# A change to a kernel

A Trainium2 kernel in raw Bass. Each change is traced through the code before it is run; then its result is given, and at the end why.

## The inputs

From the reference program:

~~~python
D_MODEL = 1024
BATCH = 1
SEQ = 256
DEPTH = 1
GRID_W = 64
CTX_LEN = 256
HEAD_DIM = 64
N_Q_HEADS = 8
N_KV_HEADS = 2
Q_GROUP = N_Q_HEADS // N_KV_HEADS
ATT_Q_W = N_Q_HEADS * HEAD_DIM
ATT_KV_W = N_KV_HEADS * HEAD_DIM
Q_BLOCK = 128
ROPE_THETA = 10000.0
ROPE_AXIS_DIM = HEAD_DIM // 2
HY_W = D_MODEL // 4
HY_ORDER = 2
HY_SHORT = 3
HY_BANDS = 16
HY_EMB = 2 * HY_BANDS + 1
HY_FFN = 64
HY_DECAY_TARGET = 1e-2
HY_DECAY_SHORT_PCT = 0.3
HY_DECAY_LONG_PCT = 1.5
FN_GROUPS = 4
FN_GROUP_W = D_MODEL // 16
FN_W = FN_GROUPS * FN_GROUP_W
MIX_W = ATT_Q_W + HY_W + FN_W
N_BRANCH = 3
OFF_Q = 0
OFF_K = OFF_Q + ATT_Q_W
OFF_V = OFF_K + ATT_KV_W
OFF_HY = OFF_V + ATT_KV_W
OFF_FN = OFF_HY + (HY_ORDER + 1) * HY_W
OFF_GATE = OFF_FN + FN_W
IN_W = OFF_GATE + N_BRANCH * D_MODEL
N_EXPERTS = 16
EXPERT_FF = 2 * D_MODEL
CAPACITY_FACTOR = 2
EPS = 1e-6
DEPTH_2 = 2
RWKV_WIDTH = D_MODEL // 4
RWKV_HEADS = RWKV_WIDTH // HEAD_DIM
RWKV_DECAY_LORA = 64
RWKV_ICLR_LORA = 64
MLA_V = 64
def setup_inputs(seed=0):
    out = dict(first_inputs(seed))
    for name, value in second_inputs(seed + 1).items():
        if name != "x":
            out[name + "_2"] = value
    return out
def setup_inputs(seed=0):
    import zlib
    import numpy as np
    out = dict(_drawn_inputs(seed))
    spreads = {}
    factors = {'ctx': 3.986,
     'norm1_g': 5.975,
     'norm2_g': 6.934,
     'q_gain': 8.0,
     'k_gain': 8.0,
     'hy_short_b': 7.852,
     'hy_f_b1': 6.227,
     'hy_f_b2': 5.088,
     'hy_f_freq': 8.0,
     'rwkv_w_up_2': 8.0,
     'rwkv_a_up_2': 3.103,
     'rwkv_k_k_2': 5.522,
     'rwkv_k_a_2': 5.595,
     'rwkv_ln_g_2': 8.0,
     'rwkv_ln_b_2': 8.0,
     'mla_q_norm_g_2': 8.0,
     'mla_kv_norm_g_2': 8.0,
     'ret_gn_g_2': 7.663}
    for name, (base, spread) in spreads.items():
        noise = np.random.default_rng([zlib.crc32(name.encode()), seed]).standard_normal(out[name].shape)
        drawn = base * np.exp(spread * noise) if base else spread * noise
        out[name] = jnp.asarray(drawn.astype(out[name].dtype))
    for name, factor in factors.items():
        out[name] = (out[name] * factor).astype(out[name].dtype)
    return out
~~~

## The kernel

This version passes the check below. Parts that the changes do not touch are left out, as marked.

~~~python
from contextlib import ExitStack
import numpy as np
import concourse.bass as bass
from concourse import mybir
P = 128
D = 1024
KD = D // P
T = 256
NT = T // P
HEAD = 64
E = 16
CAP = 2 * T // E
FF_E = 2 * D
KE = FF_E // P
D_FF = 2816
KF = D_FF // P
# ... lines 17 to 21 left out
RING_COLS = 24576
# ... lines 23 to 27 left out
MUL, ADD, SUB, MAX = ALU.mult, ALU.add, ALU.subtract, ALU.max
def shape_tables():
# ... lines 30 to 32 left out
    ident = np.eye(P)
# ... lines 34 to 112 left out
def blocks(w, n_order="kn"):
    *lead, k, n = w.shape
    w = w.reshape(*lead, k // P, P, n // P, P)
    nl = len(lead)
    w = w.transpose(*range(nl), nl + 1, nl + 2, nl, nl + 3)
    return w.reshape(*lead, P, (n // P) * (k // P) * P)
def panels(w, blk):
    *lead, k, n = w.shape
# ... lines 121 to 132 stand in the diff
        v = np.concatenate([v, v])
    return v.reshape(-1, P).T
def interleave(a, b):
    *lead, k, n = a.shape
    return np.stack([a.reshape(*lead, k, n // P, P), b.reshape(*lead, k, n // P, P)], -2).reshape(*lead, k, 2 * n)
# ... lines 138 to 143 left out
def fields(widths):
    at, out = 0, {}
# ... lines 146 to 149 left out
def host_layout(i):
    def pad(a):
        return np.concatenate([a, np.zeros((P - a.shape[0],) + a.shape[1:], a.dtype)], 0)
    rows = lambda a: a.reshape(-1, P, a.shape[-1]).transpose(1, 0, 2).reshape(P, -1)
    o = {}
    o["x"], o["ctx"] = i["x"][0], i["ctx"][0]
# ... lines 156 to 162 stand in the diff
    up = np.stack([i["w_gate"][0].reshape(E, KD, P, FF_E), i["w_up"][0].reshape(E, KD, P, FF_E)], 3)
    down = i["w_down"][0].reshape(E, 4, 4, P, D).transpose(0, 2, 3, 1, 4)
    o["w_expert"] = np.concatenate([up.reshape(E, KD, P, 4 * D), down.reshape(E, 4, P, 4 * D)], 1)
    o["vec1"] = np.concatenate([
        column(i["c"]), column(i["c_ctx"]), column(i["b_mod"]), column(i["norm1_g"]), column(i["norm2_g"]),
        column(i["q_gain"]), column(i["k_gain"]), column(i["hy_short_w"]), column(i["hy_short_b"]),
        column(i["hy_f_b1"]), column(i["hy_f_b2"]), column(i["hy_f_freq"]), column(i["hy_bias"]),
        column(i["final_g"]), column(i["c_2"]), column(i["final_norm_g_2"])], 1)
# ... lines 171 to 181 stand in the diff
    o["w_in_2"] = panels(np.concatenate([wi[..., :kpe], wi[..., kpe + 32:], wi[..., kpe:kpe + 32], gap,
                                         np.zeros(wi.shape[:2] + (P,), wi.dtype)], 2), 16)
    o["w_out_2"] = panels(i["w_out_2"], 16)
    o["vec2"] = np.stack([np.concatenate([
# ... lines 186 to 194 left out
class Stage:
    count = 0
    def __init__(self, nc, name):
        Stage.count += 1
        self.nc, self.name = nc, f"{name}_{Stage.count}"
# ... lines 200 to 202 left out
    def sb(self, name, shape, dt=F32):
        return self.stack.enter_context(self.nc.sbuf_tensor(f"{self.name}_{name}", shape, dt))[:]
    def sem(self, name):
        self.sems.append(self.stack.enter_context(self.nc.semaphore(f"{self.name}_{name}")))
        return self.sems[-1]
    def block(self):
        return self.nc.Block()
    def __exit__(self, kind, value, trace):
        if kind is None and self.sems:
            with self.nc.Block() as block:
                @block.gpsimd
                def _(pool):
                    for s in self.sems:
                        pool.sem_clear(s)
        self.stack.close()
class Chain:
    def __init__(self, eng, sem):
        self.eng, self.sem, self.n = eng, sem, 0
    def __call__(self, ins):
        self.n += 1
        ins.then_inc(self.sem, 1)
        self.eng.wait_ge(self.sem, self.n)
def over(eng, n):
    return eng.Fori(0, n) if n > 1 else ExitStack()
def stream(nc, st, ring, src, turns, slots, blk, mm, act=None, dve=None, act_wait=()):
    loaded = [st.sem(f"loaded{u}") for u in range(slots)]
    panel_done = st.sem("panel_done")
    act_done = st.sem("act_done")
    bank_free = st.sem("bank_free")
    cols = blk * P
    slot = [ring[:, u * cols:(u + 1) * cols] for u in range(slots)]
    with st.block() as block:
        @block.sync
        def _(sp):
            for u in range(slots):
                sp.dma_start(slot[u], src[u]).then_inc(loaded[u], 16)
# ... lines 239 to 274 left out
def norm_modulate(nc, c, ps, groups):
    with Stage(nc, "norm") as st:
        w = T * len(groups)
        sq = st.sb("sq", [P, KD, w])
        root = st.sb("root", [P, w])
        rstd = st.sb("rstd", [P, w])
        squared, summed, rooted, inverted, scaled = (
            st.sem(n) for n in ("squared", "summed", "rooted", "inverted", "scaled"))
        with st.block() as block:
            @block.scalar
            def _(sc):
# ... lines 286 to 288 left out
                sc.activation(root[:, :], ps[0][:, 0:w], ACT.Sqrt, bias=c["eps"][:, 0:1],
                              scale=1.0 / D).then_inc(rooted, 1)
# ... lines 291 to 297 left out
            def _(pe):
                pe.wait_ge(squared, len(groups))
                for k in range(KD):
                    mm = pe.matmul(ps[0][:, 0:w], c["ones"][:, :], sq[:, k], start=k == 0, stop=k == KD - 1)
                mm.then_inc(summed, 1)
# ... lines 303 to 316 left out
            def _(sp):
                for dst, src in pairs:
                    sp.dma_start(dst, src).then_inc(landed, 16)
                sp.wait_ge(landed, 16 * len(pairs))
# ... lines 321 to 323 left out
        rows = st.sb("rows", [P, n, NT, D])
        landed, turned, copied = st.sem("landed"), st.sem("turned"), st.sem("copied")
# ... lines 326 to 328 left out
            def _(sp):
                for g, src in enumerate(loads):
                    sp.dma_start(rows[:, g], src.rearrange("(t p) d -> p t d", p=P)).then_inc(landed, 16)
# ... lines 332 to 340 left out
            def _(ve):
                for j, (g, t, h) in enumerate(jobs):
                    ve.wait_ge(turned, j + 1)
                    ve.tensor_copy(outs[g][:, 4 * h:4 * h + 4, t * P:(t + 1) * P],
                                   ps[j][:, :].rearrange("p (k n) -> p k n", n=P)).then_inc(copied, 1)
def modulation(nc, st, c, ring, ps, src, n_tiles, cond, which, mod, bias):
    slots, per_tile, width = 8, KD // 2, 3 * P
    rows = st.sb("rows", [P, 2, width])
    loaded = [st.sem(f"loaded{u}") for u in range(slots)]
    panel_done, rows_out, turned, added = (st.sem(k) for k in ("panel_done", "rows_out", "turned", "added"))
    cols = 8 * width
    slot = [ring[:, u * cols:(u + 1) * cols] for u in range(slots)]
# ... lines 353 to 409 left out
        scored, lowest, exped, inverted, scaled, turned, copied, mixed, stored = (st.sem(n) for n in (
            "scored", "lowest", "exped", "inverted", "scaled", "turned", "copied", "mixed", "stored"))
# ... lines 412 to 492 left out
        sq = st.sb("sq", [P, n * w])
        root = st.sb("root", [P, n * w])
        squared, summed, rooted, inverted, scaled = (
            st.sem(k) for k in ("squared", "summed", "rooted", "inverted", "scaled"))
        with st.block() as block:
            @block.scalar
            def _(sc):
                sc.activation(sq[:, :], flat, ACT.Square).then_inc(squared, 1)
                for g in range(groups):
                    sc.wait_ge(summed, g + 1)
                    sc.activation(root[:, g * 512:(g + 1) * 512], ps[g][:, :], ACT.Sqrt, bias=c["eps"][:, 0:1],
                                  scale=1.0 / HEAD).then_inc(rooted, 1)
            @block.tensor
            def _(pe):
                pe.wait_ge(squared, 1)
                for g in range(groups):
                    pe.matmul(ps[g][:, :], c["ones_head"][:, :], sq[:, g * 512:(g + 1) * 512],
                              start=True, stop=True).then_inc(summed, 1)
# ... lines 511 to 524 left out
        turned = st.sb("turned", [rows, n, T])
        swapped, by_sin, by_cos = st.sem("swapped"), st.sem("by_sin"), st.sem("by_cos")
        pairs = (n + 1) // 2
        with st.block() as block:
            @block.tensor
            def _(pe):
                for j in range(pairs):
                    k = min(2, n - 2 * j)
                    pe.matmul(ps[j][0:rows, 0:k * T], swap, x[:, 2 * j:2 * j + k],
                              start=True, stop=True).then_inc(swapped, 1)
# ... lines 535 to 549 left out
        turned, copied = st.sem("turned"), st.sem("copied")
# ... lines 551 to 592 left out
        consts, layer, angled, sined, filtered, windowed, sized, summed, normed, transformed, chain = (
            st.sem(n) for n in ("consts", "layer", "angled", "sined", "filtered", "windowed", "sized", "summed",
                                "normed", "transformed", "chain"))
        with st.block() as block:
            @block.sync
            def _(sp):
                sp.dma_start(feats[:, :], cst["hy_feats"]).then_inc(consts, 16)
                sp.dma_start(window[:, :, :], cst["hy_window"]).then_inc(consts, 16)
                sp.dma_start(dft[:, :, :], cst["dft_filter"]).then_inc(consts, 16)
                sp.dma_start(masked[:, :], cst["ones_but_first"]).then_inc(consts, 16)
# ... lines 603 to 661 left out
        turned, copied, transformed, mixed, inverse, gated, products = (
            st.sem(n) for n in ("turned", "copied", "transformed", "mixed", "inverse", "gated", "products"))
# ... lines 664 to 712 left out
            def _(sp):
                sp.dma_start(chan[:, :], cst["fn_channel"]).then_inc(consts, 16)
                sp.dma_start(token[:, :, :], cst["fn_token"]).then_inc(consts, 16)
# ... lines 716 to 742 left out
            small = st.sb("small", [P, SM1_COLS])
            load_all(nc, [(small[:, :], I["small1"])])
            hyena_spectrum(nc, c, ps, cst, small, vec, spec)
        proj = mx.sb("proj", [P, 36, T])
        mix = mx.sb("mix", [P, 8, T])
# ... lines 748 to 750 left out
                def mm(pe, q, u, w):
                    for j in range(2):
                        for k in range(KD):
                            m = pe.matmul(ps[j][:, :], w[:, j * KD + k], hT[:, k], start=k == 0, stop=k == KD - 1)
                    return m
                def act(sc, q, u):
                    sc.activation(kv[:, 0], ps[0][:, :], ACT.Copy)
                    return sc.activation(kv[:, 1], ps[1][:, :], ACT.Copy)
# ... lines 759 to 766 left out
                def act(sc, q, u):
                    return sc.activation(pairs[:, q], ps[u % 2][:, :], ACT.Copy)
# ... lines 769 to 785 left out
                    def _(pe):
                        pe.matmul(ps[0][:, :], perm[:, 1], kv[:, 0], start=True, stop=True).then_inc(swapped, 1)
                    @block.vector
                    def _(ve):
                        ve.wait_ge(swapped, 1)
                        ve.tensor_copy(k_other[:, :], ps[0][:, :])
# ... lines 792 to 828 left out
                def _(sc):
                    sc.activation(proj[:, 12:36], proj[:, 12:36], ACT.Sigmoid)
            with Stage(nc, "w_branch") as s2:
                summed = s2.sem("summed")
# ... lines 833 to 856 left out
        def mm(pe, q, u, w):
            for j in range(2):
                for k in range(KD):
                    m = pe.matmul(ps[u % 2][:, j * T:(j + 1) * T], w[:, j * KD + k], x[:, k],
                                  start=k == 0, stop=k == KD - 1)
            return m
        def dve(ve, q, u):
            for j in range(2):
                n = 2 * q + j
                m = ve.scalar_tensor_tensor(xT[:, n], ps[u % 2][:, j * T:(j + 1) * T], gate[:, n:n + 1], xT[:, n],
                                            MUL, ADD)
            return m
        stream(nc, st, ring, src, 1, n_panels, 16, mm, dve=dve)
# ... lines 870 to 882 left out
        slots = st.sb("slots", [P, CAP])
# ... lines 884 to 886 left out
        logits, highest, exped, shared, turned, chain, placed, placed_t, chosen, loaded = (
            st.sem(n) for n in ("logits", "highest", "exped", "shared", "turned", "chain", "placed", "placed_t",
                                "chosen", "loaded"))
        with st.block() as block:
            @block.sync
            def _(sp):
                sp.dma_start(slots[:, :], cst["slots"]).then_inc(loaded, 16)
# ... lines 894 to 910 left out
            def _(sc):
                for t in range(NT):
                    sc.wait_ge(highest, NT)
                    sc.activation(e1[:, t], ps[0][:, t * E:(t + 1) * E], ACT.Exp, bias=top[:, t:t + 1],
                                  accum_out=tot[:, t:t + 1]).then_inc(exped, 1)
# ... lines 916 to 963 left out
            def _(ve):
                for k in range(KD):
                    ve.wait_ge(gathered, k + 1)
                    ve.tensor_copy(x_sel[:, k], ps[k][:, :])
def experts(nc, c, ps, ring, src, x_sel, place, xT, gate):
    up_panels, down_panels = KD, 4
    slots, n = 6, KD + 4
    cols = 4 * D
    with Stage(nc, "experts") as st:
        x_cur = st.sb("x_cur", [P, KD, CAP])
        silu = st.sb("silu", [P, 512])
        hid = st.sb("hid", [P, 512])
        hidT = st.sb("hidT", [P, 4, 4, CAP])
        y = st.sb("y", [P, D])
        loaded = [st.sem(f"loaded{u}") for u in range(slots)]
        x_ready, panel_done, silu_done, hid_done, turned, turned_out, y_low, y_high, placed, added = (
            st.sem(k) for k in ("x_ready", "panel_done", "silu_done", "hid_done", "turned", "turned_out", "y_low",
                                "y_high", "placed", "added"))
        slot = [ring[:, u * cols:(u + 1) * cols] for u in range(slots)]
        xs = x_sel.rearrange("p k (e s) -> p k e s", s=CAP)
        quarter = [slice(g * CAP, (g + 1) * CAP) for g in range(4)]
        with st.block() as block:
# ... lines 986 to 997 left out
            def _(pe):
                with pe.Fori(0, E) as e:
# ... lines 1000 to 1024 left out
                    for half in range(2):
                        pe.wait_ge(added, e * 2 + (half + 1))
# ... lines 1027 to 1032 left out
            def _(sc):
                with sc.Fori(0, E) as e:
                    sc.activation(x_cur, xs[:, :, e], ACT.Copy).then_inc(x_ready, 1)
                    sc.wait_ge(panel_done, e * n + up_panels)
                    sc.activation(silu, ps[0], ACT.Silu).then_inc(silu_done, 1)
                    sc.wait_ge(turned, e + 1)
                    sc.activation(hidT.rearrange("p s g c -> p (s g c)"), ps[4], ACT.Copy).then_inc(turned_out, 1)
                    sc.wait_ge(panel_done, e * n + n)
                    sc.activation(y[:, 0:512], ps[2], ACT.Copy).then_inc(y_low, 1)
            @block.vector
            def _(ve):
                ve.sem_inc(added, 1)
                with ve.Fori(0, E) as e:
                    ve.wait_ge(silu_done, e + 1)
                    ve.tensor_tensor(hid, ps[1], silu, MUL).then_inc(hid_done, 1)
                    ve.wait_ge(panel_done, e * n + n)
                    ve.tensor_copy(y[:, 512:D], ps[3]).then_inc(y_high, 1)
                    for half in range(2):
# ... lines 1051 to 1055 left out
                        m.then_inc(added, 1)
def first_block(nc, c, ps, ring, I, cst, vec, cond, xT, hT):
    v = lambda k: vec[:, V1[k][0]:V1[k][1]]
    with Stage(nc, "first") as st:
        mod = st.sb("mod", [P, 48, 2])
        gain = st.sb("gain", [P, 3, KD])
# ... lines 1062 to 1067 left out
                def _(ve):
                    for j in range(2):
                        ve.scalar_tensor_tensor(gain[:, j], mod[:, 8:16, j], 1.0, v("norm1"), ADD, MUL)
                    ve.scalar_tensor_tensor(gain[:, 2], mod[:, 32:40, 0], 1.0, v("norm2"), ADD, MUL)
# ... lines 1072 to 1075 left out
        with Stage(nc, "moe") as s2:
            place = s2.sb("place", [P, E, T])
            x_sel = s2.sb("x_sel", [P, KD, 512])
            with Stage(nc, "choose") as s3:
                router = s3.sb("router", [P, KD * E])
                load_all(nc, [(router, I["small1"][:, SM1["router"][0]:SM1["router"][1]])])
# ... lines 1082 to 1087 stand in the diff
    def take(self, *dims, rows=P):
        n = 1
        for d in dims:
# ... lines 1091 to 1097 stand in the diff
        return a.rearrange(f"p ({' '.join(names)}) -> p {' '.join(names)}", **dict(zip(names[1:], dims[1:])))
def rotary_tables(nc, cst, positions, tables):
    with Stage(nc, "rotary") as st:
        pos_i = st.sb("pos_i", [P, T], I32)
# ... lines 1102 to 1105 left out
        landed, chain, angles, sines = (st.sem(n) for n in ("landed", "chain", "angles", "sines"))
        with st.block() as block:
            @block.sync
            def _(sp):
                sp.dma_start(pos_i, positions).then_inc(landed, 16)
                sp.dma_start(freq, cst["rot_freq"]).then_inc(landed, 16)
            @block.vector
            def _(ve):
# ... lines 1114 to 1120 left out
                ve.sem_inc(angles, 1)
                ve.wait_ge(sines, 1)
                for j in range(3):
                    ve.tensor_scalar(tables[:, j, 1], ang[:, j, 0], freq[:, 2 * j + 1:2 * j + 2], None, MUL)
            @block.scalar
            def _(sc):
                sc.wait_ge(angles, 1)
                for j in range(3):
# ... lines 1129 to 1158 stand in the diff
    with Stage(nc, "head_norm") as st:
        sq = ar.take(2, T)
        root = ar.take(2, T)
        flat = lambda a: a.rearrange("p a b -> p (a b)")
        meaned, centred, squared, summed, rooted, chain = (
            st.sem(n) for n in ("meaned", "centred", "squared", "summed", "rooted", "chain"))
        with st.block() as block:
            @block.tensor
            def _(pe):
                head_sums(pe, c, ps[0], x).then_inc(meaned, 1)
                pe.wait_ge(squared, 1)
                head_sums(pe, c, ps[1], sq).then_inc(summed, 1)
            @block.scalar
            def _(sc):
                sc.wait_ge(centred, 1)
                sc.activation(sq, x, ACT.Square).then_inc(squared, 1)
                sc.wait_ge(summed, 1)
                sc.activation(flat(root), ps[1], ACT.Sqrt, bias=eps, scale=1.0 / HEAD).then_inc(rooted, 1)
            @block.vector
            def _(ve):
                link = Chain(ve, chain)
                ve.wait_ge(meaned, 1)
                ve.scalar_tensor_tensor(flat(x), ps[0], -1.0 / HEAD, flat(x), MUL, ADD).then_inc(centred, 1)
                ve.wait_ge(rooted, 1)
# ... lines 1183 to 1189 left out
def retention(nc, c, ps, ring, cst, proj, tables, vec, out):
# ... lines 1191 to 1203 left out
    with Stage(nc, "retention") as st:
        rated, signed, spread, decayed, scored, weighted, mixed = (
            st.sem(n) for n in ("rated", "signed", "spread", "decayed", "scored", "weighted", "mixed"))
        with st.block() as block:
            @block.scalar
            def _(sc):
                sc.activation(lg, v("log_rate"), ACT.Exp).then_inc(rated, 1)
                for h in range(4):
                    sc.wait_ge(spread, 2 * h + 2)
                    sc.activation(decay[:, h], decay[:, h], ACT.Exp).then_inc(decayed, 1)
# ... lines 1214 to 1251 left out
            def _(sc):
                sc.activation(proj[:, 20:22], proj[:, 20:22], ACT.Silu).then_inc(opened, 1)
            @block.vector
            def _(ve):
                ve.wait_ge(opened, 1)
                ve.tensor_tensor(out, y, proj[:, 20:22], MUL)
def latent_attention(nc, c, ps, ring, cst, proj, tables, vec, small, out):
# ... lines 1259 to 1262 left out
    sq = ar.take(5, T)
    root = ar.take(2, T)
# ... lines 1265 to 1271 left out
    with Stage(nc, "latent_norm") as st:
        squared, summed, rooted, inverted, scaled, projected, copied = (
            st.sem(n) for n in ("squared", "summed", "rooted", "inverted", "scaled", "projected", "copied"))
# ... lines 1275 to 1338 left out
def rwkv(nc, c, ps, ring, cst, z, vec, small, out):
# ... lines 1340 to 1342 left out
    with Stage(nc, "rwkv") as rw:
# ... lines 1344 to 1347 left out
        gate = rw.sb("gate", [P, 2, T])
# ... lines 1349 to 1373 left out
        ar.at = mark
# ... lines 1375 to 1473 left out
        ar.at = mark
# ... lines 1475 to 1484 left out
                def _(sp):
                    sp.dma_start(tri, cst["tri"]).then_inc(landed, 16)
# ... lines 1487 to 1523 left out
                def _(sp):
                    sp.dma_start(levels[:, 0], cst["level_fwd"]).then_inc(landed, 16)
                    sp.dma_start(levels[:, 1], cst["level_bwd"]).then_inc(landed, 16)
# ... lines 1527 to 1533 left out
                        ve.tensor_tensor(xt[:, g], c["ident"].unsqueeze(1).broadcast_to([P, 4, P]), xt[:, g], SUB)
# ... lines 1535 to 1579 left out
        with Stage(nc, "chunks") as st:
# ... lines 1581 to 1583 left out
            told, copied, solved, negated, carried, scaled, read = (
                st.sem(n) for n in ("told", "copied", "solved", "negated", "carried", "scaled", "read"))
            head = lambda half, pair: slice((2 * pair + half) * HEAD, (2 * pair + half + 1) * HEAD)
            order = [(0, 0), (1, 1), (0, 1), (1, 0)]
            with st.block() as block:
                @block.tensor
                def _(pe):
                    for s, (d, n) in enumerate(order):
# ... lines 1592 to 1595 left out
                        for half in range(2):
                            rows = slice(half * HEAD, (half + 1) * HEAD)
# ... lines 1598 to 1614 left out
                        if s < 2:
                            pe.wait_ge(negated, s + 1)
                            for half in range(2):
                                rows = slice(half * HEAD, (half + 1) * HEAD)
# ... lines 1619 to 1627 left out
                    for n in range(NT):
                        col = slice(n * P, (n + 1) * P)
                        for half in range(2):
                            rows = slice(half * HEAD, (half + 1) * HEAD)
# ... lines 1632 to 1643 left out
                def _(sc):
                    for s, (d, n) in enumerate(order):
                        for half in range(2):
                            sc.wait_ge(told, 2 * s + half + 1)
                            sc.activation(rhs[:, 2 * d + n, 2 * half:2 * half + 2],
                                          ps[half][:, 0:P].rearrange("p (a b) -> p a b", b=HEAD),
                                          ACT.Copy).then_inc(copied, 1)
                @block.vector
                def _(ve):
                    for s, (d, n) in enumerate(order):
# ... lines 1654 to 1656 left out
                        if s < 2:
                            ve.wait_ge(carried, s + 1)
                            for pair in range(2):
                                u = 2 * d + pair
                                ve.tensor_scalar(state[:, d, pair], ps[3 + d][:, pair * HEAD:(pair + 1) * HEAD],
                                                 ehalf[:, u, 0:1], ehalf[:, u, 1:2], MUL, MUL).then_inc(scaled, 1)
# ... lines 1663 to 1666 left out
        ar.at = mark
        head_norm(nc, c, ps, ar, y, c["eps"][:, 2:3], v("ln_g", 0, 2), v("ln_b", 0, 2), y)
        with Stage(nc, "bonus") as st:
            prod = ar.take(2, T)
            multiplied, summed, chain = st.sem("multiplied"), st.sem("summed"), st.sem("chain")
            with st.block() as block:
                @block.tensor
                def _(pe):
                    pe.wait_ge(multiplied, 1)
                    head_sums(pe, c, ps[0], prod).then_inc(summed, 1)
                @block.vector
                def _(ve):
                    link = Chain(ve, chain)
                    for j in range(2):
                        link(ve.scalar_tensor_tensor(prod[:, j], r[:, j], v("r_k", j), k[:, j], MUL, MUL))
                    ve.sem_inc(multiplied, 1)
                    ve.wait_ge(summed, 1)
                    link(ve.tensor_tensor(prod, ps[0].rearrange("p (a b) -> p a b", b=T), vv, MUL))
# ... lines 1685 to 1733 stand in the diff
V1, V1_COLS = fields(VEC1)
# ... lines 1735 to 1740 stand in the diff
        turn_tokens(nc, c, ps, lambda j: xT[:, j % KD, (j // KD) * P:(j // KD + 1) * P], NT * KD,
                    lambda g: rows[:, g // 2, (g % 2) * 512:(g % 2 + 1) * 512].rearrange("p (k n) -> p k n", n=P))
        stored = st.sem("stored")
        with st.block() as block:
            @block.sync
            def _(sp):
                sp.dma_start(out.rearrange("(t p) d -> p t d", p=P), rows).then_inc(stored, 16)
                sp.wait_ge(stored, 16)
def program(nc, I, cst, out, dbg=None, first=True):
    with ExitStack() as ctx:
# ... lines 1751 to 1757 stand in the diff
        c = {k: sb(k, [P, P]) for k in ("ident", "ones", "ones_head", "zeros")}
        c["eps"] = sb("eps", [P, 3])
        load_all(nc, [(c[k], cst[k]) for k in ("ident", "ones", "ones_head")] + [(vec, I["vec1"])])
        with nc.Block() as block:
            @block.gpsimd
            def _(pool):
                pool.memset(cond[:, :, 3:32], 0.0)
            @block.scalar
            def _(sc):
                for j, k in enumerate(("c", "c_ctx", "c_2")):
                    sc.activation(cond[:, :, j], vec[:, V1[k][0]:V1[k][1]], ACT.Silu)
            @block.vector
            def _(ve):
                ve.memset(c["zeros"], 0.0)
                for j, e in enumerate((EPS, RET_EPS, RWKV_EPS)):
# ... lines 1773 to 1782 stand in the diff
            second_block(nc, c, ps, ring, I, cst, vec, cond, xT, hT, tables, dbg)
        store(nc, c, ps, xT, out)
def kernel(**inputs):
    import concourse.bacc as bacc
    from concourse.bass_utils import run_bass_kernel_spmd
    data = host_layout({k: np.asarray(a) for k, a in inputs.items()})
    tables = shape_tables()
# ... lines 1790 to 1799 left out
~~~

## The check

Each version is built for the chip and then run in the instruction-level simulator with its race detector on. The run must end, and the outputs must be finite and agree with the reference within bounds. A version can fail by a data race, a semaphore race, a deadlock, NaN or inf, wrong values, a read of memory that it has not written, or a refusal by the build. The simulator fills memory that was never written with NaN and refuses most reads of bytes that still belong to an earlier tile.

## Change 1, to the kernel above

~~~diff
--- before.py
+++ after.py
@@ -121,12 +121,12 @@
     b = blocks(w).reshape(*lead, P, -1, blk * P)
     nl = len(lead)
     return np.ascontiguousarray(b.transpose(*range(nl), nl + 1, nl, nl + 2))
-def wide_tiles(w):
+def wide_tiles(w, width):
     *lead, k, n = w.shape
     nl = len(lead)
-    w = w.reshape(*lead, k // (2 * P), 2, P, n // 1536, 1536)
+    w = w.reshape(*lead, k // (2 * P), 2, P, n // width, width)
     w = w.transpose(*range(nl), nl + 3, nl, nl + 2, nl + 1, nl + 4)
-    return w.reshape(*lead, -1, P, 2 * 1536)
+    return w.reshape(*lead, -1, P, 2 * width)
 def column(v):
     v = np.asarray(v).reshape(-1)
     if v.size < P:
@@ -156,7 +156,7 @@
     w = i["w_in"][0]
     o["w_kv"] = panels(w[:, 512:768], 16)
     o["w_in"] = panels(np.concatenate([w[:, :512], w[:, 768:]], 1), 16)
-    o["w_mod"] = wide_tiles(i["w_mod"][0])
+    o["w_mod"] = wide_tiles(i["w_mod"][0], 1536)
     wb = i["w_branch"][0]
     o["w_branch"] = panels(wb, 16)
     o["w_out"] = panels(i["w_out"][0], 16)
@@ -171,11 +171,11 @@
     o["small1"] = np.concatenate([pad(i["hy_f_w1"][0]), pad(i["hy_f_w2"][0]), pad(i["hy_f_w3"][0]),
                                   rows(i["w_router"][0])], 1)
     o["positions"] = np.broadcast_to(i["positions_2"].reshape(1, T), (P, T))
-    o["w_ada"] = wide_tiles(i["w_ada_2"])
+    o["w_ada"] = wide_tiles(i["w_ada_2"], 1024)
     for n in "12":
         wi = i[f"w_ff{n}_in_2"]
-        o[f"w_ff{n}_in"] = panels(interleave(wi[..., :D_FF], wi[..., D_FF:]), 16)
-        o[f"w_ff{n}_out"] = panels(i[f"w_ff{n}_out_2"], KF)
+        o[f"w_ff{n}"] = np.concatenate([panels(interleave(wi[..., :D_FF], wi[..., D_FF:]), 16),
+                                        panels(i[f"w_ff{n}_out_2"], 16)], 1)
     wi = i["w_in_2"]
     kpe = RWKV_COLS + 640
     gap = np.zeros(wi.shape[:2] + (P - 32,), wi.dtype)
@@ -1082,6 +1082,282 @@
                 route(nc, c, ps, cst, router, hT, place, x_sel)
             experts(nc, c, ps, ring, I["w_expert"], x_sel, place, xT, mod[:, 40:48, 0])
         norm_modulate(nc, c, ps, [(xT, xT, v("final_g"), None)])
+BLK = 16
+SLOTS = 11
+SIDE = 4
+class Dense:
+    def __init__(self, nc, st, c, ring, ps, xT, hT, first_slot=0):
+        self.c, self.ps, self.xT, self.hT, self.first_slot = c, ps, xT, hT, first_slot
+        self.slots = [ring[:, u * BLK * P:(u + 1) * BLK * P] for u in range(SLOTS)]
+        self.loaded = [st.sem(f"loaded{u}") for u in range(SLOTS)]
+        self.panel_done, self.bank_free, self.silu_done = (st.sem(n) for n in ("panel_done", "bank_free", "silu_done"))
+        self.chunk_done, self.x_updated, self.squared = (st.sem(n) for n in ("chunk_done", "x_updated", "squared"))
+        self.summed, self.rooted, self.inverted = (st.sem(n) for n in ("summed", "rooted", "inverted"))
+        self.scaled, self.h_ready = st.sem("scaled"), st.sem("h_ready")
+        self.sq = st.sb("sq", [P, 4, T])
+        self.root = st.sb("root", [P, T])
+        self.rstd = st.sb("rstd", [P, T])
+        self.silu = st.sb("silu", [P, 3, T])
+    def slot(self, u):
+        return (u + self.first_slot) % SLOTS
+    def act_square(self, sc, m, k):
+        if 8 * m + k >= 4:
+            sc.wait_ge(self.summed, 8 * m + k - 3)
+        sc.activation(self.sq[:, k % 4], self.xT[:, k], ACT.Square).then_inc(self.squared, 1)
+    def pe_sum(self, pe, m, k):
+        pe.wait_ge(self.squared, 8 * m + k + 1)
+        if m and k == 0:
+            pe.wait_ge(self.rooted, m)
+        pe.matmul(self.ps[6][:, 0:T], self.c["ones"], self.sq[:, k % 4], start=k == 0, stop=k == KD - 1)\
+            .then_inc(self.summed, 1)
+    def act_norm(self, sc, m, shift):
+        sc.wait_ge(self.summed, 8 * m + 8)
+        sc.activation(self.root, self.ps[6][:, 0:T], ACT.Sqrt, bias=self.c["eps"][:, 0:1], scale=1.0 / D)\
+            .then_inc(self.rooted, 1)
+        for k in range(KD):
+            sc.wait_ge(self.scaled, 8 * m + k + 1)
+            sc.activation(self.hT[:, k], self.hT[:, k], ACT.Identity, bias=shift[:, k:k + 1])\
+                .then_inc(self.h_ready, 1)
+    def dve_norm(self, ve, m, gain):
+        ve.wait_ge(self.rooted, m + 1)
+        ve.reciprocal(self.rstd, self.root).then_inc(self.inverted, 1)
+        ve.wait_ge(self.inverted, m + 1)
+        for k in range(KD):
+            ve.scalar_tensor_tensor(self.hT[:, k], self.xT[:, k], gain[:, k:k + 1], self.rstd, MUL, MUL)\
+                .then_inc(self.scaled, 1)
+    def pe_pair(self, pe, i, u, q, loads, m):
+        s = self.slot(u)
+        w = self.slots[s].rearrange("p (b n) -> p b n", n=P)
+        pe.wait_ge(self.loaded[s], i * 16 + 16 * (loads[s] + 1))
+        pe.wait_ge(self.bank_free, q + u + 1)
+        for j in range(2):
+            for k in range(KD):
+                if u == 0 and j == 0:
+                    pe.wait_ge(self.h_ready, 8 * m + k + 1)
+                mm = pe.matmul(self.ps[u % 3][:, j * T:(j + 1) * T], w[:, j * KD + k], self.hT[:, k],
+                               start=k == 0, stop=k == KD - 1)
+        mm.then_inc(self.panel_done, 1)
+    def act_gate(self, sc, u, q):
+        sc.wait_ge(self.panel_done, q + u + 1)
+        sc.activation(self.silu[:, u % 3], self.ps[u % 3][:, 0:T], ACT.Silu).then_inc(self.silu_done, 1)
+    def dve_gate(self, ve, u, q, hid):
+        ve.wait_ge(self.silu_done, q + u + 1)
+        ve.tensor_tensor(hid[:, q + u], self.ps[u % 3][:, T:2 * T], self.silu[:, u % 3], MUL)\
+            .then_inc(self.bank_free, 1)
+    def pe_add(self, pe, x, nk, n, loads, u0, m=None):
+        for q in range(KD):
+            if n + q >= 2:
+                pe.wait_ge(self.x_updated, n + q - 1)
+            for k in range(nk):
+                b = q * nk + k
+                s = self.slot(u0 + b // BLK)
+                if b % BLK == 0:
+                    pe.wait_ge(self.loaded[s], 16 * (loads[s] + 1))
+                w = self.slots[s][:, b % BLK * P:(b % BLK + 1) * P]
+                mm = pe.matmul(self.ps[3 + q % 2][:, 0:T], w, x[:, k], start=k == 0, stop=k == nk - 1)
+            mm.then_inc(self.chunk_done, 1)
+            if m is not None and q:
+                self.pe_sum(pe, m, q - 1)
+        if m is not None:
+            self.pe_sum(pe, m, KD - 1)
+    def dve_add(self, ve, n, gain):
+        for q in range(KD):
+            ve.wait_ge(self.chunk_done, n + q + 1)
+            ve.scalar_tensor_tensor(self.xT[:, q], self.ps[3 + q % 2][:, 0:T], gain[:, q:q + 1], self.xT[:, q],
+                                    MUL, ADD).then_inc(self.x_updated, 1)
+    def act_squares(self, sc, n, m):
+        for q in range(KD):
+            sc.wait_ge(self.x_updated, n + q + 1)
+            self.act_square(sc, m, q)
+def chunks_of(panel, nk):
+    return -(-(panel + 1) * BLK // nk)
+def layer_in(nc, st, c, ring, ps, xT, hT, cond, vec, small, mod, gain, proj, vec_src, small_src, w_ada, w_ff, w_in):
+    d = Dense(nc, st, c, ring, ps, xT, hT)
+    side = ring[:, SLOTS * BLK * P:]
+    side_loaded = [st.sem(f"side_loaded{u}") for u in range(SIDE)]
+    side_done, rows_out, turned, added, gained, vec_here, small_here = (
+        st.sem(n) for n in ("side_done", "rows_out", "turned", "added", "gained", "vec_here", "small_here"))
+    rows = st.sb("rows", [P, 3, 2 * P])
+    side_slots = [side[:, u * BLK * P:(u + 1) * BLK * P] for u in range(SIDE)]
+    hid = proj[:, 0:KF]
+    head, rest = 12, 24
+    beside = [(0, 1), (2,), (3,), (4,), (5,), (6,), (7,), (8,), (9,), (10, 11), ()]
+    ends = {2: 0, 6: 1, 9: 2}
+    turns_tile = {3: 0, 7: 1, 10: 2}
+    bias = vec[:, V2["b_ada"][0]:V2["b_ada"][1]].rearrange("p (t g n) -> p t g n", g=4, n=2)
+    mods = mod.rearrange("p (t g n) -> p t g n", g=4, n=2)
+    before = [0] * 3 + [1] * 8
+    with st.block() as block:
+        @block.sync
+        def _(sp):
+            sp.dma_start(vec, vec_src).then_inc(vec_here, 16)
+            for a in range(head):
+                if a < SIDE:
+                    sp.dma_start(side_slots[a], w_ada[a]).then_inc(side_loaded[a], 16)
+                else:
+                    sp.dma_start(d.slots[a - 1], w_ada[a]).then_inc(d.loaded[a - 1], 16)
+            for u in range(3):
+                sp.dma_start(d.slots[u], w_ff[u]).then_inc(d.loaded[u], 16)
+            for n in range(SIDE):
+                sp.wait_ge(side_done, n + 1)
+                sp.dma_start(side_slots[n], w_ada[head + n]).then_inc(side_loaded[n], 16)
+            for u in range(3, SLOTS):
+                sp.wait_ge(side_done, u + 2)
+                sp.dma_start(d.slots[u], w_ff[u]).then_inc(d.loaded[u], 16)
+            for i in range(2):
+                for u in range(SLOTS):
+                    sp.wait_ge(d.panel_done, i * SLOTS + u + 1)
+                    sp.dma_start(d.slots[u], w_ff[(i + 1) * SLOTS + u]).then_inc(d.loaded[u], 16)
+                    for n in beside[u]:
+                        n += i * 12
+                        if n + SIDE < rest:
+                            sp.wait_ge(side_done, head + n + 1)
+                            sp.dma_start(side_slots[n % SIDE], w_ada[head + n + SIDE])\
+                                .then_inc(side_loaded[n % SIDE], 16)
+            for j in range(12):
+                if j < 6:
+                    sp.wait_ge(d.chunk_done, chunks_of(j, KF))
+                else:
+                    sp.wait_ge(d.panel_done, KF + j - 5)
+                sp.dma_start(d.slots[j % 6], w_in[j]).then_inc(d.loaded[j % 6], 16)
+                if j == 5:
+                    sp.wait_ge(side_done, head + rest)
+                    sp.dma_start(small, small_src).then_inc(small_here, 16)
+            sp.wait_ge(small_here, 16)
+        @block.tensor
+        def _(pe):
+            def tile_panel(w, j, n):
+                if j == 0:
+                    pe.wait_ge(rows_out, n + 1)
+                w = w.rearrange("p (k g n) -> p k g n", k=2, g=4)
+                for k in range(2):
+                    for g in range(4):
+                        mm = pe.matmul(ps[5][32 * g:32 * g + 32, 0:2 * P], cond[:, 2 * j + k], w[:, k, g],
+                                       start=j == 0 and k == 0, stop=j == 3 and k == 1)
+                mm.then_inc(side_done, 1)
+            def turn(t, n):
+                pe.wait_ge(rows_out, n + 2)
+                pe.wait_ge(added, n + 1)
+                for j in range(2):
+                    mm = pe.transpose(ps[7][:, j * P:(j + 1) * P], rows[:, t, j * P:(j + 1) * P], c["ident"])
+                mm.then_inc(turned, 1)
+            for k in range(KD):
+                d.pe_sum(pe, 0, k)
+            for t in range(3):
+                for j in range(4):
+                    a = 4 * t + j
+                    if a < SIDE:
+                        pe.wait_ge(side_loaded[a], 16)
+                        tile_panel(side_slots[a], j, t)
+                    else:
+                        pe.wait_ge(d.loaded[a - 1], 16)
+                        tile_panel(d.slots[a - 1], j, t)
+                turn(t, t)
+            with pe.Fori(0, 2) as i:
+                for u in range(SLOTS):
+                    d.pe_pair(pe, i, u, i * SLOTS, before, 0)
+                    for n in beside[u]:
+                        pe.wait_ge(side_loaded[n % SIDE], i * 48 + 16 * (n // SIDE + 2))
+                        tile_panel(side_slots[n % SIDE], n % 4, i * 3 + (3 + n // 4))
+                    if u in turns_tile:
+                        turn(turns_tile[u], i * 3 + (3 + turns_tile[u]))
+            loads = [b + 2 for b in before]
+            d.pe_add(pe, hid, KF, 0, loads, 0, 1)
+            loads = [n + 1 for n in loads]
+            with pe.Fori(0, 2) as i:
+                for u in range(6):
+                    d.pe_pair(pe, i, u, i * 6 + KF, loads, 1)
+        @block.scalar
+        def _(sc):
+            sc.sem_inc(rows_out, 1)
+            def tile_rows(t, n):
+                sc.wait_ge(side_done, n * 4 + 4)
+                sc.wait_ge(added, n + 1)
+                sc.activation(rows[:, t], ps[5][:, 0:2 * P], ACT.Copy).then_inc(rows_out, 1)
+            for k in range(KD):
+                d.act_square(sc, 0, k)
+            for t in range(3):
+                tile_rows(t, t)
+            d.act_norm(sc, 0, mod[:, 0:8])
+            with sc.Fori(0, 2) as i:
+                for u in range(SLOTS):
+                    d.act_gate(sc, u, i * SLOTS)
+                    if u in ends:
+                        tile_rows(ends[u], i * 3 + (3 + ends[u]))
+            d.act_squares(sc, 0, 1)
+            d.act_norm(sc, 1, mod[:, 24:32])
+            pairs = proj.rearrange("p (q a) t -> p q (a t)", a=2)
+            with sc.Fori(0, 2) as i:
+                for u in range(6):
+                    sc.wait_ge(d.panel_done, i * 6 + (KF + u + 1))
+                    sc.activation(pairs[:, i * 6 + u], ps[u % 3], ACT.Copy).then_inc(d.bank_free, 1)
+        @block.vector
+        def _(ve):
+            ve.sem_inc(d.bank_free, 2)
+            ve.sem_inc(added, 1)
+            def tile_add(n):
+                ve.wait_ge(turned, n + 1)
+                sums = ps[7][:, 0:2 * P].rearrange("p (n g v) -> p g n v", n=2, g=4)
+                ve.tensor_tensor(mods[:, n], sums[:, :, :, 2], bias[:, n], ADD).then_inc(added, 1)
+            ve.wait_ge(vec_here, 16)
+            for t in range(3):
+                tile_add(t)
+            ve.wait_ge(added, 4)
+            ve.tensor_scalar(gain[:, 0], mod[:, 8:16], 1.0, None, ADD)
+            ve.tensor_scalar(gain[:, 3], mod[:, 16:24], 0.5, None, MUL).then_inc(gained, 1)
+            ve.wait_ge(gained, 1)
+            d.dve_norm(ve, 0, gain[:, 0])
+            with ve.Fori(0, 2) as i:
+                for u in range(SLOTS):
+                    d.dve_gate(ve, u, i * SLOTS, hid)
+                    if u in turns_tile:
+                        tile_add(i * 3 + (3 + turns_tile[u]))
+            ve.wait_ge(added, 10)
+            for j in (1, 2):
+                ve.tensor_scalar(gain[:, j], mod[:, 24 * j + 8:24 * j + 16], 1.0, None, ADD)
+            ve.tensor_scalar(gain[:, 4], mod[:, 64:72], 0.5, None, MUL).then_inc(gained, 1)
+            ve.wait_ge(gained, 2)
+            d.dve_add(ve, 0, gain[:, 3])
+            d.dve_norm(ve, 1, gain[:, 1])
+def layer_out(nc, st, c, ring, ps, xT, hT, vec, mod, gain, mix, hid, w_out, w_ff):
+    d = Dense(nc, st, c, ring, ps, xT, hT, 4)
+    before = [1] * 4 + [0] * 7
+    with st.block() as block:
+        @block.sync
+        def _(sp):
+            for j in range(4):
+                sp.dma_start(d.slots[j], w_out[j]).then_inc(d.loaded[j], 16)
+            for u in range(SLOTS):
+                if u >= 7:
+                    sp.wait_ge(d.chunk_done, chunks_of(u - 7, KD))
+                sp.dma_start(d.slots[d.slot(u)], w_ff[u]).then_inc(d.loaded[d.slot(u)], 16)
+            with sp.Fori(1, 3) as i:
+                for u in range(SLOTS):
+                    sp.wait_ge(d.panel_done, i * SLOTS + (u + 1 - SLOTS))
+                    sp.dma_start(d.slots[d.slot(u)], w_ff[i * SLOTS + u]).then_inc(d.loaded[d.slot(u)], 16)
+        @block.tensor
+        def _(pe):
+            d.pe_add(pe, mix, KD, 0, [0] * SLOTS, 7, 0)
+            with pe.Fori(0, 2) as i:
+                for u in range(SLOTS):
+                    d.pe_pair(pe, i, u, i * SLOTS, before, 0)
+            d.pe_add(pe, hid, KF, KD, [b + 2 for b in before], 0)
+        @block.scalar
+        def _(sc):
+            d.act_squares(sc, 0, 0)
+            d.act_norm(sc, 0, mod[:, 48:56])
+            with sc.Fori(0, 2) as i:
+                for u in range(SLOTS):
+                    d.act_gate(sc, u, i * SLOTS)
+        @block.vector
+        def _(ve):
+            ve.sem_inc(d.bank_free, 2)
+            d.dve_add(ve, 0, mod[:, 40:48])
+            d.dve_norm(ve, 0, gain[:, 2])
+            with ve.Fori(0, 2) as i:
+                for u in range(SLOTS):
+                    d.dve_gate(ve, u, i * SLOTS, hid)
+            d.dve_add(ve, KD, gain[:, 4])
 class Arena:
     def __init__(self, ring):
         self.ring, self.at = ring, 0
@@ -1091,7 +1367,7 @@
             n *= d
         a = self.ring[0:rows, self.at:self.at + n]
         self.at += n
-        assert self.at <= RING_COLS
+        assert self.at <= MIX_COLS
         if len(dims) == 1:
             return a
         names = "abcd"[:len(dims)]
@@ -1129,30 +1405,6 @@
                     sc.activation(ang[:, j, 0], ang[:, j, 1], ACT.Sin)
                     m = sc.activation(tables[:, j, 0], tables[:, j, 0], ACT.Sin)
                 m.then_inc(sines, 1)
-def feed_forward(nc, c, ps, ring, w_in, w_out, xT, hT, gate):
-    with Stage(nc, "ff") as st:
-        hid = st.sb("hid", [P, KF, T])
-        silu = st.sb("silu", [P, 2, T])
-        with Stage(nc, "ff_in") as s2:
-            def mm(pe, q, u, w):
-                for j in range(2):
-                    for k in range(KD):
-                        m = pe.matmul(ps[u % 2][:, j * T:(j + 1) * T], w[:, j * KD + k], hT[:, k, 0:T],
-                                      start=k == 0, stop=k == KD - 1)
-                return m
-            def act(sc, q, u):
-                return sc.activation(silu[:, u % 2], ps[u % 2][:, 0:T], ACT.Silu)
-            def dve(ve, q, u):
-                return ve.tensor_tensor(hid[:, q], ps[u % 2][:, T:2 * T], silu[:, u % 2], MUL)
-            stream(nc, s2, ring, w_in, 2, KF // 2, 16, mm, act, dve)
-        with Stage(nc, "ff_out") as s2:
-            def mm(pe, q, u, w):
-                for k in range(KF):
-                    m = pe.matmul(ps[u % 2][:, 0:T], w[:, k], hid[:, k], start=k == 0, stop=k == KF - 1)
-                return m
-            def dve(ve, q, u):
-                return ve.scalar_tensor_tensor(xT[:, q], ps[u % 2][:, 0:T], gate[:, q:q + 1], xT[:, q], MUL, ADD)
-            stream(nc, s2, ring, w_out, 1, KD, KF, mm, dve=dve)
 def head_sums(pe, c, bank, x):
     return pe.matmul(bank[:, 0:512], c["ones_head"], x.rearrange("p a b -> p (a b)"), start=True, stop=True)
 def head_norm(nc, c, ps, ar, x, eps, gain, bias, out):
@@ -1685,49 +1937,23 @@
                     link(ve.tensor_tensor(prod, prod, y, ADD))
                     ve.tensor_tensor(out, prod, gate, MUL)
 def second_block(nc, c, ps, ring, I, cst, vec1, cond, xT, hT, tables, dbg=None):
+    small = ring[:, MIX_COLS:]
     with nc.Fori(0, 2) as l, Stage(nc, "layer") as ly:
         vec = ly.sb("vec", [P, V2_COLS])
-        mod = ly.sb("mod", [P, 72, 1])
+        mod = ly.sb("mod", [P, 72])
         gain = ly.sb("gain", [P, 5, KD])
-        v = lambda k: vec[:, V2[k][0]:V2[k][1]]
-        load_all(nc, [(vec, I["vec2"][l])])
-        with Stage(nc, "modulate") as st:
-            modulation(nc, st, c, ring, ps, I["w_ada"][l], 6, cond, (2,), mod, v("b_ada"))
-            with st.block() as block:
-                @block.vector
-                def _(ve):
-                    for j in range(3):
-                        ve.tensor_scalar(gain[:, j], mod[:, 24 * j + 8:24 * j + 16, 0], 1.0, None, ADD)
-                    for j in range(2):
-                        ve.tensor_scalar(gain[:, 3 + j], mod[:, 48 * j + 16:48 * j + 24, 0], 0.5, None, MUL)
-        norm_modulate(nc, c, ps, [(xT, hT[:, :, 0:T], gain[:, 0], mod[:, 0:8, 0])])
-        feed_forward(nc, c, ps, ring, I["w_ff1_in"][l], I["w_ff1_out"][l], xT, hT, gain[:, 3])
-        norm_modulate(nc, c, ps, [(xT, hT[:, :, 0:T], gain[:, 1], mod[:, 24:32, 0])])
-        with Stage(nc, "mixer2") as st:
-            proj = st.sb("proj", [P, 24, T])
-            mix = st.sb("mix", [P, 8, T])
-            with Stage(nc, "w_in_2") as s2:
-                pairs = proj.rearrange("p (q a) t -> p q (a t)", a=2)
-                def mm(pe, q, u, w):
-                    for j in range(2):
-                        for k in range(KD):
-                            m = pe.matmul(ps[u % 2][:, j * T:(j + 1) * T], w[:, j * KD + k], hT[:, k, 0:T],
-                                          start=k == 0, stop=k == KD - 1)
-                    return m
-                def act(sc, q, u):
-                    return sc.activation(pairs[:, q], ps[u % 2], ACT.Copy)
-                stream(nc, s2, ring, I["w_in_2"][l], 2, 6, 16, mm, act)
-            with Stage(nc, "branches") as s2:
-                small = s2.sb("small", [P, SM2_COLS])
-                load_all(nc, [(small, I["small2"][l])])
-                latent_attention(nc, c, ps, ring, cst, proj, tables, vec, small, mix[:, 2:6])
-                retention(nc, c, ps, ring, cst, proj, tables, vec, mix[:, 6:8])
-                rwkv(nc, c, ps, ring, cst, proj[:, 0:9], vec, small, mix[:, 0:2])
-            if dbg:
-                dbg(nc, l, mix=mix)
-            add_projection(nc, ring, ps, I["w_out_2"][l], 4, mix, xT, mod[:, 40:48, 0])
-        norm_modulate(nc, c, ps, [(xT, hT[:, :, 0:T], gain[:, 2], mod[:, 48:56, 0])])
-        feed_forward(nc, c, ps, ring, I["w_ff2_in"][l], I["w_ff2_out"][l], xT, hT, gain[:, 4])
+        proj = ly.sb("proj", [P, 24, T])
+        mix = ly.sb("mix", [P, 8, T])
+        with Stage(nc, "layer_in") as st:
+            layer_in(nc, st, c, ring, ps, xT, hT, cond, vec, small, mod, gain, proj, I["vec2"][l], I["small2"][l],
+                     I["w_ada"][l], I["w_ff1"][l], I["w_in_2"][l])
+        latent_attention(nc, c, ps, ring, cst, proj, tables, vec, small, mix[:, 2:6])
+        retention(nc, c, ps, ring, cst, proj, tables, vec, mix[:, 6:8])
+        rwkv(nc, c, ps, ring, cst, proj[:, 0:9], vec, small, mix[:, 0:2])
+        if dbg:
+            dbg(nc, l, mix=mix)
+        with Stage(nc, "layer_out") as st:
+            layer_out(nc, st, c, ring, ps, xT, hT, vec, mod, gain, mix, proj[:, 0:KF], I["w_out_2"][l], I["w_ff2"][l])
         if dbg:
             dbg(nc, l, xT=xT)
     norm_modulate(nc, c, ps, [(xT, xT, vec1[:, V1["final_2"][0]:V1["final_2"][1]], None)])
@@ -1735,6 +1961,8 @@
 V2, V2_COLS = fields(VEC2)
 SM1, SM1_COLS = fields(SMALL1)
 SM2, SM2_COLS = fields(SMALL2)
+RING2_COLS = (SLOTS + SIDE) * BLK * P
+MIX_COLS = RING2_COLS - SM2_COLS
 def store(nc, c, ps, xT, out):
     with Stage(nc, "store") as st:
         rows = st.sb("rows", [P, NT, D])
@@ -1751,7 +1979,6 @@
         def sb(name, shape):
             return ctx.enter_context(nc.sbuf_tensor(name, shape, F32))[:]
         ps = [ctx.enter_context(nc.psum_tensor(f"bank{j}", [P, 512], F32))[:] for j in range(8)]
-        ring = sb("ring", [P, RING_COLS])
         xT = sb("xT", [P, KD, T])
         vec = sb("vec", [P, V1_COLS])
         cond = sb("cond", [P, KD, 32])
@@ -1773,10 +2000,12 @@
                     ve.memset(c["eps"][:, j:j + 1], e)
         if first:
             with Stage(nc, "hidden") as st:
+                ring = st.sb("ring", [P, RING_COLS])
                 first_block(nc, c, ps, ring, I, cst, vec, cond, xT, st.sb("hT", [P, KD, 2 * T]))
         else:
             turn_features(nc, c, ps, [I["x"]], [xT])
         with Stage(nc, "hidden") as st:
+            ring = st.sb("ring", [P, RING2_COLS])
             hT = st.sb("hT", [P, KD, T])
             tables = st.sb("tables", [P, 3, 2, T])
             rotary_tables(nc, cst, I["positions"], tables)
~~~

### Trace

1. Hunks in order:
   - `wide_tiles(w, width)`: w_mod keeps 1536, w_ada becomes 1024.
   - `w_ff1` and `w_ff2` each become one concatenated panel array.
   - New `Dense`, `layer_in`, `layer_out`: eleven ring slots, four side slots, semaphores, all eight banks.
   - `Arena.take`: limit becomes MIX_COLS.
   - `feed_forward` removed.
   - `second_block`: rewritten, with `small` placed at the ring's tail, and `mod` now [P,72].
   - RING2_COLS and MIX_COLS defined.
   - `ring` moved into the two "hidden" stages.

2. Panel counts. w_ada has 9216/1024 = 9 tiles of 1024/256 = 4 row pairs, so 36 panels, equal to `head + rest` = 12 + 24. The gate/up matrix has 44 column blocks × 8 / 16 = 22 panels and the down matrix 8 × 22 / 16 = 11. The total of 33 matches `w_ff[(i + 1) * SLOTS + u]`, whose highest index is 2·11 + 10 = 32.

3. Are the ring loads and their counts consistent in `layer_in`? Panels a = 4..11 go to slots 3..10. Slot u is refilled after `sp.wait_ge(side_done, u + 2)`, which is panel a = u + 1 finished. `before` is 0 for slots 0..2 and 1 for 3..10, so the first pair waits for 16 or 32, and i adds 16. In `pe_add`, `b + 2` gives 48 or 64. The down panels sit in slots 0..10 and w_in reuses 0..5 after `chunks_of(j, KF)`: j = 0 gives 1, j = 5 gives ceil(96/22) = 5. For j = 6 the wait is panel_done 23, the first w_in pair. Each reload follows a consumer that had already waited for the earlier load, so no two loads on one semaphore overlap.

4. Side panels: rest panel n uses slot n % 4, waiting for 16·(n//4 + 2), plus 48 per turn of i. For n = 0 that is 32: the head load plus one more. For n = 11, i = 1 it is 48 + 64 = 112 = seven loads, and 1 + 24/4 = 7. `sp.wait_ge(side_done, head + n + 1)` covers slot reuse. `small` is loaded after side_done 36, when the side area is idle.

5. Tiles: `rows_out` starts at 1, and tile n's first panel waits for n + 1, meaning tile n − 1 was copied out of bank 5. `turn` waits for `rows_out` n + 2 and `added` n + 1, so bank 7 is free. `ends` {2,6,9} matches `beside`: n = 3 is done at u = 2, n = 7 at u = 6, n = 11 at u = 9. Could PE stall on ACT here? At u = 3, i = 0 the wait is rows_out 5, which ACT supplies after gates 0..2, whose panels are already finished. No cycle.

6. Mapping: rows partition 32g + v, column j·128 + p, transposes to ps[7][p, j·128 + 32g + v]; `sums[:, :, :, 2]` takes g, n = j, and `mods` index t·8 + 2g + j is feature block order. It agrees with the slot's `(k g n)` layout, n = 256. Each g has its own quadrant of bank 5, so its `start` clears only that quadrant, as the Trainium skill's PSUM page describes the zero region.

7. Norm: the sum for m = 1 waits `rooted` 1 before reusing bank 6. `sq` slot k % 4 is rewritten after summed 8m + k − 3; m = 1, k = 0 needs 5, the reader of k = 4. `hT` is scaled by DVE, shifted by ACT after `scaled`, and PE waits `h_ready` per k. `gain[:, 0]` is read after `gained`, and `added` 4 = 1 + 3 tiles. All close.

8. Pair banks: bank u % 3 repeats at distance 2 across the loop edge: g = 9 (u = 9) and g = 11 (u = 0) both use bank 0. `bank_free` starts at 2, and pair g waits for g + 1, so g − 1 gates must be done. For g = 11 that is ten gates, 0..9, including g = 9. `silu` has the same indices and is covered. For w_in, g = 22 waits for 23, so 21 gates, including g = 20 on bank 0.

9. `hid` is written by `ve.tensor_tensor(hid[:, q + u], ...)` with `.then_inc(self.bank_free, 1)`. It is read by PE in `pe_add` as `x[:, k]`, k = 0..21. What orders the last writes before those reads? `feed_forward` had separate stages with a block end between "ff_in" and "ff_out"; that edge is gone. The only PE wait that carries gate completion is in `pe_pair`. The last pair, i = 1, u = 10, waits for 11 + 10 + 1 = 22, meaning 22 − 2 = 20 gates: hid 0..19. Slices 20 and 21 are not covered.

10. Look for another edge into `pe_add` at q = 0.
    - `x_updated` is skipped, since n + q = 0.
    - Blocks 0..21 use slots 0 and 1. Their `loaded` waits lead back to panel_done 12 and 13, PE's own counts, plus side_done.
    - The `turn` at u = 10, i = 1 has n = 8. It waits rows_out 10, posted by ACT after its own gate 20 activation, which does not wait for DVE gate 20. It also waits added 9, posted by DVE at u = 7 of that turn, before gates 20 and 21.
    - `pe_sum` comes only after chunk 0, and its `squared` needs `x_updated`.

    None of these follows DVE gates 20 and 21.

11. So PE's k = 20 and k = 21 matmuls of chunk 0 are unordered with DVE's writes of hid 20 and 21. Gate 21 must first see panel_done 22, run Silu on ACT, then multiply on DVE, while PE runs two transposes and twenty matmuls. Timing may well favour the data, but engines synchronise only through semaphores, per the Trainium skill's architecture overview, and none stands here. It is a read-after-write across engines with no edge.

12. `layer_out` repeats this: after its pairs, `pe_add(pe, hid, KF, KD, ...)` waits x_updated 7 at q = 0, met by the first `dve_add` long before the gates. Its slots otherwise agree: slot(7) = 0 for mix, `before` 1 for slots 0..3, refill waits i·11 + u − 10.

13. The SBUF total cannot be formed: V1_COLS, V2_COLS and parts of the rwkv stage are left out. The ring is 30720 columns or 122,880 bytes, and the first block's ring no longer coexists with it.

14. Weighing: slot counts, tiles, norms and pair banks close. The open place is hid 20 and 21, certain as a missing edge on every schedule though values may come out right. A race detector following semaphores should report a data race in the first feed-forward of `layer_in`. Wrong values or deadlock have no support in the trace.

Verdict before the run: it fails with a data race (chance of passing: 8 in 100).

### Result

The version failed with a data race.

~~~text
RaceCondition: Single-core race (core 0)
READ(layer_42_proj) without proper synchronization with prior op WRITE(layer_42_proj) which is DVE instruction #548, but this READ is only synchronized with DVE instructions through #547.
Prior Instruction I-5406 : DVE TensorTensor out=[dt.float32@layer_42_proj_set:R[DVE_tmp_5411][[6144, 128], [1, 256]]] in=[dt.float32@bank0_set+256:[[512, 128], [1, 256]], dt.float32@layer_in_43_silu_set:[[768, 128], [1, 256]]] op=AluOpType.mult  update:S[layer_in_43_bank_free]++1
Current Instruction I-4674 :  PE Matmult out=[dt.float32@bank3_set:[[512, 128], [1, 256]]] in=[dt.float32@layer_42_proj_set+5120:[[6144, 128], [1, 256]], dt.float32@hidden_40_ring_set+2560:[[30720, 128], [1, 128]]] start_tensor_calc=False stop_tensor_calc=False tile_size=(128, 128) tile_position=(0, 0) 
~~~

## Trying a fix

Steps 9 to 11 found this: PE I-4674 reads `layer_42_proj_set+5120`, slice 20, synchronised through DVE #547, not #548. A repair can count all 22 gates plus the initial 2 before `pe_add` reads `hid`; step 12's twin in `layer_out` needs a repair too.

~~~diff
--- before.py
+++ after.py
@@ -1263,4 +1263,5 @@
                         turn(turns_tile[u], i * 3 + (3 + turns_tile[u]))
             loads = [b + 2 for b in before]
+            pe.wait_ge(d.bank_free, KF + 2)
             d.pe_add(pe, hid, KF, 0, loads, 0, 1)
             loads = [n + 1 for n in loads]
@@ -1342,4 +1343,5 @@
                 for u in range(SLOTS):
                     d.pe_pair(pe, i, u, i * SLOTS, before, 0)
+            pe.wait_ge(d.bank_free, KF + 2)
             d.pe_add(pe, hid, KF, KD, [b + 2 for b in before], 0)
         @block.scalar
~~~

A `bank_free` of 24 means every gate has written its `hid` slice, so both reads of slices 20 and 21 are ordered. The DVE reaches 24 without needing `pe_add`, so no cycle arises. The ACT increments for `w_in` follow later PE panels and so come after the wait. The remaining risk is a fault in the mixer stages or `layer_out`, which the first race may have hidden. Chance of passing: 86 in 100.

The patched version passed the check.

The pass confirms that the added wait ends the reported race and that the check finds no other fault in the patched version; the patched version was not run on a chip. It cures the fault in both calls. It orders slightly more than needed: chunk 0's matmuls on slices 0 to 19 wait for the last two gates as well. The `layer_out` hunk was not tested alone.

## Why change 1 failed

The deciding rule is the Trainium skill's architecture overview: engines run in parallel and synchronise only through semaphores. In the kernel before the change, the removed `feed_forward` used separate "ff_in" and "ff_out" stages, whose boundary likely ordered these reads; the body of `stream` is partly left out. A chip may therefore read stale `hid`, though timing may hide it (not run).

The trace in hindsight. The forecast before the first run was right. Steps 9 and 10 decided it: they counted the gates and eliminated the other edges into `pe_add` (`x_updated`, `loaded`, the `turn` waits and `pe_sum`). Step 9 is too strong where it calls the wait in `pe_pair` the only PE wait that carries gate completion: the wait in `turn` for `added` 9 also follows gates 0 to 18 in DVE order, but not gates 20 and 21, so the finding stands. The message confirms slice 20; slice 21 follows from the same count but is not named. The failing run did not report the `layer_out` gap of step 12; there the code alone shows it, and the patched version adds the same wait in that place. Step 13 left the SBUF total open because it rested on left-out lines; that version was built and run, so the total fits.

To carry over. When two stages are merged into one block, list the buffers that the stage boundary ordered and check that the consumer is ordered after the producer's final writes; a bank-reuse wait that starts with credits, counted as here, does not by itself cover that many last writes.
